# A change to a kernel

A Trainium2 kernel in Tile. Each change is traced through the code before it is run; then its result is given, and at the end why.

## The inputs

From the reference program:

~~~python
D_MODEL = 2048
BATCH = 1
SEQ = 256
DEPTH = 1
A_HEADS = 8
A_HEAD_DIM = 128
A_WIDTH = A_HEADS * A_HEAD_DIM
MOBA_BLOCK = 256
MOBA_TOPK = 3
MOBA_QBLOCK = 64
R_HEADS = 4
R_QK_DIM = 256
R_V_DIM = 512
R_QK_WIDTH = R_HEADS * R_QK_DIM
R_V_WIDTH = R_HEADS * R_V_DIM
R_CHUNK = 256
_FF_RAW = -(-8 * D_MODEL // 3)
D_FF = -(-_FF_RAW // 256) * 256
EPS = 1e-6
SEQ_ALIGN = 256
kernel_name = "moba_retention_gated_hybrid"
_drawn_inputs = setup_inputs
def setup_inputs(seed: int = 0) -> dict:
    key = jax.random.key(seed)
    ks = jax.random.split(key, 12)
    _, in_cols = _split_points()
    f32 = jnp.float32
    def w(k, shape, fan_in):
        return jax.random.normal(k, shape, f32) * (fan_in ** -0.5)
    def gain(k, shape):
        return 1.0 + 0.02 * jax.random.normal(k, shape, f32)
    return {
        "x": jax.random.normal(ks[0], (BATCH, SEQ, D_MODEL), f32),
        "w_in": w(ks[1], (DEPTH, D_MODEL, in_cols), D_MODEL),
        "w_o_attn": w(ks[2], (DEPTH, A_WIDTH, D_MODEL), A_WIDTH),
        "w_o_ret": w(ks[3], (DEPTH, R_V_WIDTH, D_MODEL), R_V_WIDTH),
        "w_out": w(ks[4], (DEPTH, D_MODEL, D_MODEL), D_MODEL),
        "q_norm": gain(ks[5], (DEPTH, A_HEAD_DIM)),
        "k_norm": gain(ks[6], (DEPTH, A_HEAD_DIM)),
        "norm_mix": gain(ks[7], (DEPTH, D_MODEL)),
        "norm_ffn": gain(ks[8], (DEPTH, D_MODEL)),
        "w_ffn_in": w(ks[9], (DEPTH, D_MODEL, 2 * D_FF), D_MODEL),
        "w_ffn_out": w(ks[10], (DEPTH, D_FF, D_MODEL), D_FF),
    }
def setup_inputs(seed=0):
    import zlib
    import numpy as np
    out = dict(_drawn_inputs(seed))
    spreads = {}
    factors = {'q_norm': 8.0, 'k_norm': 8.0, 'norm_mix': 3.675, 'norm_ffn': 4.09}
    for name, (base, spread) in spreads.items():
        noise = np.random.default_rng([zlib.crc32(name.encode()), seed]).standard_normal(out[name].shape)
        drawn = base * np.exp(spread * noise) if base else spread * noise
        out[name] = __import__('jax').numpy.asarray(drawn.astype(out[name].dtype))
    for name, factor in factors.items():
        out[name] = (out[name] * factor).astype(out[name].dtype)
    return out
~~~

## The kernel

This version passes the check below.

~~~python
import math
from contextlib import ExitStack
import concourse.bass as bass
import concourse.tile as tile
from concourse import mybir
from concourse._compat import with_exitstack
from concourse.masks import make_identity
F32 = mybir.dt.float32
F32R = mybir.dt.float32r
AF = mybir.ActivationFunctionType
ALU = mybir.AluOpType
AX = mybir.AxisListType
PSUM = bass.MemoryType.PSUM
P = 128
S = 256
NB = S // P
D = 2048
NK = D // P
NC = 512
AH, AD = 8, 128
RH, RD, RV = 4, 256, 512
FF = 5632
NJ = FF // NC
NF = FF // P
EPS = 1e-6
FAR = 1e30
LOAD_KT = 4
FIRST = 4
WARM = 9
SPLIT_KT = 2
LOAD_AHEAD = 8
SPLIT_AHEAD = 3
@with_exitstack
def hybrid_layer_kernel(ctx, tc, xt, x, w_in, w_oa, w_or, w_out, qg, kg, gm, gf, w_fi, w_fo, out):
    nc = tc.nc
    const = ctx.enter_context(tc.tile_pool(name="const", bufs=1))
    big = ctx.enter_context(tc.tile_pool(name="big", bufs=1))
    wp = ctx.enter_context(tc.tile_pool(name="wp", bufs=1))
    ep = ctx.enter_context(tc.tile_pool(name="ep", bufs=1))
    sp = ctx.enter_context(tc.tile_pool(name="sp", bufs=1))
    ps = ctx.enter_context(tc.tile_pool(name="ps", bufs=1, space=PSUM))
    count = [0]
    def nm(s):
        count[0] += 1
        return f"{s}_{count[0]}"
    def unit(dt=F32R, shape=(P, 2048)):
        return big.tile(list(shape), dt, tag="u", bufs=14, name=nm("u"))
    def pair():
        return ep.tile([P, NB, NC], F32, tag="e", bufs=6, name=nm("e"))
    def small(w):
        return sp.tile([P, w], F32, tag="s", bufs=24, name=nm("s"))
    def bank():
        return ps.tile([P, NC], F32, tag="sd", bufs=4, name=nm("sd"))
    def split(hi, lo, src, scale=None):
        if scale is None:
            nc.scalar.activation(hi, src, AF.Copy)
            nc.vector.tensor_tensor(lo, src, hi, op=ALU.subtract)
        else:
            nc.scalar.activation(hi, src, AF.Copy, scale=scale)
            nc.vector.scalar_tensor_tensor(lo, src, scale, hi, op0=ALU.mult, op1=ALU.subtract)
    def mm3(o, lhs, rhs, start=True, stop=True):
        (lh, ll), (rh, rl) = lhs, rhs
        nc.tensor.matmul(o, lh, rh, start=start, stop=False)
        nc.tensor.matmul(o, lh, rl, start=False, stop=False)
        nc.tensor.matmul(o, ll, rh, start=False, stop=stop)
    def rsqrt(a, w):
        r = small(w)
        t = small(w)
        nc.scalar.activation(r, a, AF.Sqrt)
        nc.vector.reciprocal(r, r)
        nc.vector.tensor_tensor(t, r, r, op=ALU.mult)
        nc.vector.tensor_tensor(t, t, a, op=ALU.mult)
        nc.vector.tensor_scalar(t, t, -0.5, 1.5, op0=ALU.mult, op1=ALU.add)
        nc.vector.tensor_tensor(r, r, t, op=ALU.mult)
        return r
    chunks = []
    groups = []
    def add_chunk(w, cols, kts, lhs, evac, before=None):
        ci = len(chunks)
        chunks.append(dict(w=w, cols=cols, kts=kts, lhs=lhs, evac=evac, before=before))
        j = 0
        while j < len(kts):
            n = 1 if ci == 0 and j < FIRST else SPLIT_KT
            i = j - j % LOAD_KT
            groups.append(dict(c=ci, first=(j == 0), last=(j + n >= len(kts)), load=i, off=j - i, n=n, j=j))
            j += n
    raws = {}
    def emit_load(g):
        G = groups[g]
        C = chunks[G["c"]]
        key = (G["c"], G["load"])
        if key in raws:
            return
        kts = C["kts"][G["load"]:G["load"] + LOAD_KT]
        t = wp.tile([P, LOAD_KT, NC], F32, tag="raw", bufs=3, name=nm("raw"))
        step = groups[g]["n"] if G["c"] == 0 else LOAD_KT
        for k in range(0, len(kts), step):
            kk = kts[k:k + step]
            n = len(kk)
            c0 = 0
            for a, ln in C["cols"]:
                src = C["w"][kk[0] * P:(kk[0] + n) * P, a:a + ln].rearrange("(k p) n -> p k n", p=P)
                nc.sync.dma_start(t[:, k:k + n, c0:c0 + ln], src)
                c0 += ln
            if G["c"] == 0:
                load_xt(G["load"] + k, n)
        raws[key] = t
    parts = {}
    def emit_split(g):
        G = groups[g]
        t = raws[(G["c"], G["load"])]
        hi = wp.tile([P, SPLIT_KT, NC], F32R, tag="hi", bufs=SPLIT_AHEAD + 1, name=nm("wh"))
        lo = wp.tile([P, SPLIT_KT, NC], F32R, tag="lo", bufs=SPLIT_AHEAD + 1, name=nm("wl"))
        n = G["n"]
        split(hi[:, 0:n, :], lo[:, 0:n, :], t[:, G["off"]:G["off"] + n, :])
        parts[g] = (hi, lo)
    acc = {}
    def emit_mm(g):
        G = groups[g]
        C = chunks[G["c"]]
        if G["first"]:
            acc[G["c"]] = [ps.tile([P, NC], F32, tag="pm", bufs=4, name=nm("pm")) for _ in range(NB)]
        hi, lo = parts.pop(g)
        n = G["n"]
        for b in range(NB):
            o = acc[G["c"]][b]
            bs = slice(b * P, (b + 1) * P)
            for i in range(n):
                lh, ll = C["lhs"](C["kts"][G["j"] + i])
                mm3(o, (lh[:, bs], ll[:, bs]), (hi[:, i, :], lo[:, i, :]),
                    start=G["first"] and i == 0, stop=G["last"] and i == n - 1)
    jobs = []
    now = [0]
    def later(d, fn, *a):
        count[0] += 1
        jobs.append((now[0] + d, count[0], fn, a))
    def run_jobs(upto):
        while True:
            due = [j for j in jobs if j[0] <= upto]
            if not due:
                return
            j = min(due, key=lambda j: j[:2])
            jobs.remove(j)
            j[2](*j[3])
    g_mix = const.tile([P, NK], F32, name="g_mix")
    g_ffn = const.tile([P, NK], F32, name="g_ffn")
    nc.gpsimd.dma_start(g_mix, gm)
    zero = const.tile([P, NC], mybir.dt.bfloat16, name="zero")
    nc.vector.memset(zero, 0.0)
    warm = small(4)
    nc.scalar.activation(warm, zero[:, 0:4], AF.Copy)
    wb = bank()
    for _ in range(WARM):
        nc.tensor.matmul(wb, zero[:, 0:P], zero, start=True, stop=True)
    xtv = xt.rearrange("p (k s) -> p k s", s=S)
    hT = [(unit(shape=(P, 8, S)), unit(shape=(P, 8, S))) for _ in range(2)]
    xraw = {}
    def load_xt(kt, n):
        if kt % 4 == 0:
            xraw[kt // 4] = pair().rearrange("p b (k s) -> p (b k) s", s=S)
        nc.sync.dma_start(xraw[kt // 4][:, kt % 4:kt % 4 + n, :], xtv[:, kt:kt + n, :])
    def split_xt(kt):
        h, l = hT[kt // 8]
        split(h[:, kt % 8, :], l[:, kt % 8, :], xraw[kt // 4][:, kt % 4, :], scale=g_mix[:, kt:kt + 1])
    def lhs_h(kt):
        h, l = hT[kt // 8]
        return h[:, kt % 8, :], l[:, kt % 8, :]
    ident = const.tile([P, P], F32, name="ident")
    rel = const.tile([P, 3 * P], F32, name="rel")
    dec = const.tile([P, RH, S], F32, name="dec")
    gqk = const.tile([P, 2], F32, name="gqk")
    rstd = const.tile([P, NB], F32, name="rstd")
    rstd_q = const.tile([P, NB], F32, name="rstd_q")
    rstd_n = const.tile([P, NB], F32, name="rstd_n")
    rstd_c = const.tile([P, NB], F32, name="rstd_c")
    rstd2 = const.tile([P, NB], F32, name="rstd2")
    ss = const.tile([P, NB], F32, name="ss")
    ss2 = const.tile([P, NB, 4], F32, name="ss2")
    def build_consts():
        nc.gpsimd.dma_start(g_ffn, gf)
        nc.gpsimd.dma_start(gqk[:, 0:1], qg)
        nc.gpsimd.dma_start(gqk[:, 1:2], kg)
        make_identity(nc, ident)
        nc.gpsimd.iota(rel[:, 0:P], pattern=[[-1, P]], base=0, channel_multiplier=1, allow_small_or_imprecise_dtypes=True)
        nc.gpsimd.iota(rel[:, P:3 * P], pattern=[[-1, 2 * P]], base=P, channel_multiplier=1, allow_small_or_imprecise_dtypes=True)
        nc.gpsimd.affine_select(out=rel[:, 0:P], in_=rel[:, 0:P], compare_op=ALU.is_ge, fill=FAR, base=0,
                                pattern=[[-1, P]], channel_multiplier=1)
        nc.gpsimd.affine_select(out=rel[:, P:3 * P], in_=rel[:, P:3 * P], compare_op=ALU.is_ge, fill=FAR, base=P,
                                pattern=[[-1, 2 * P]], channel_multiplier=1)
        d = pair()[:, 0, 0:S]
        nc.gpsimd.iota(d, pattern=[[1, S]], base=0, channel_multiplier=-1, allow_small_or_imprecise_dtypes=True)
        for h in range(RH):
            nc.scalar.activation(dec[:, h, :], d, AF.Exp, scale=math.log(1.0 - 2.0 ** (-5.0 - h)))
            nc.gpsimd.affine_select(out=dec[:, h, :], in_=dec[:, h, :], compare_op=ALU.is_ge, fill=0.0, base=0,
                                    pattern=[[1, S]], channel_multiplier=-1)
    xrow = {}
    def load_x():
        for b in range(NB):
            xrow[b] = unit(F32)
            nc.sync.dma_start(xrow[b], x[b * P:(b + 1) * P, :])
    def stats():
        for b in range(NB):
            t = unit(F32)
            nc.scalar.activation(t, xrow[b], AF.Square, accum_out=ss[:, b:b + 1])
        a = small(NB)
        nc.vector.tensor_scalar(a, ss, 1.0 / D, EPS, op0=ALU.mult, op1=ALU.add)
        r = rsqrt(a, NB)
        nc.vector.tensor_copy(rstd, r)
        nc.vector.tensor_scalar(rstd_q, r, AD ** -0.5, None, op0=ALU.mult)
        nc.vector.tensor_tensor(rstd_n, r, r, op=ALU.mult)
        nc.vector.tensor_scalar(rstd_c, rstd_n, RD ** -0.5, None, op0=ALU.mult)
        nc.vector.tensor_scalar(rstd_n, rstd_n, 1.0 / AD, None, op0=ALU.mult)
        xrow.clear()
        nc.gpsimd.tensor_tensor(gqk[:, 0:1], gqk[:, 0:1], gqk[:, 1:2], op=ALU.mult)
    def split4(hi, lo, src, scale, i):
        k = slice(2 * i, 2 * i + 2)
        if isinstance(scale, list):
            for j in (2 * i, 2 * i + 1):
                split(hi[:, j, :], lo[:, j, :], src[:, j, :], scale[j])
        else:
            split(hi[:, k, :], lo[:, k, :], src[:, k, :], scale)
    def transposed(d, tok, hi, lo, scale=None):
        raw = pair().rearrange("p b (k s) -> p (b k) s", s=S)
        for f in range(4):
            later(d + f, transposed_rows, tok, raw, f)
        for i in range(2):
            later(d + 4 + i, split4, hi, lo, raw, scale, i)
    def transposed_rows(tok, raw, f):
        o = raw[f * 32:(f + 1) * 32].rearrange("p k (b q t) -> p b k q t", b=NB, t=32)
        for q in range(4):
            i = tok[q * 32:(q + 1) * 32].rearrange("p b (k f) -> p b k f", f=P)
            nc.vector.transpose(o[:, :, :, q, :], i[:, :, :, f * 32:(f + 1) * 32])
    oaT = [unit(shape=(P, AH, S)) for _ in range(2)]
    def lhs_oa(kt):
        return oaT[0][:, kt, :], oaT[1][:, kt, :]
    att = {}
    def ev_qk(a, is_k):
        def f(pm):
            A = att.setdefault(a, {})
            tok = pair()
            ssq = small(NB * 4)
            for b in range(NB):
                nc.scalar.activation(tok[:, b, :], pm[b], AF.Copy)
            q2 = pair()
            nc.vector.tensor_tensor(q2, tok, tok, op=ALU.mult)
            nc.vector.tensor_reduce(ssq, q2.rearrange("p b (h d) -> p (b h) d", d=AD), axis=AX.X, op=ALU.add)
            for b in range(NB):
                nc.vector.tensor_scalar(ssq[:, b * 4:(b + 1) * 4], ssq[:, b * 4:(b + 1) * 4],
                                        rstd_n[:, b:b + 1], EPS, op0=ALU.mult, op1=ALU.add)
            r = rsqrt(ssq, NB * 4)
            rr = sp.tile([P, NB * 4], F32, tag="rr", bufs=4, name=nm("rr"))
            for b in range(NB):
                nc.vector.tensor_scalar(rr[:, b * 4:(b + 1) * 4], r[:, b * 4:(b + 1) * 4],
                                        (rstd if is_k else rstd_q)[:, b:b + 1], None, op0=ALU.mult)
            if is_k:
                t3 = tok.rearrange("p b (h d) -> p (b h) d", d=AD)
                nc.vector.tensor_tensor(t3, t3, rr.unsqueeze(2).to_broadcast([P, NB * 4, AD]), op=ALU.mult)
            else:
                A["rq"] = rr
            u = unit(shape=(P, 2, 4, S))
            A["k" if is_k else "q"] = u
            transposed(3 if is_k else 2, tok, u[:, 0], u[:, 1], gqk[:, 0:1] if is_k else None)
        return f
    def ev_va(a):
        def f(pm):
            A = att[a]
            u = unit(shape=(P, 2, NB, NC))
            for b in range(NB):
                split(u[:, 0, b, :], u[:, 1, b, :], pm[b], rstd[:, b:b + 1])
            A["v"] = u
            for h in range(4):
                later(2 + 2 * h, att_scores, a, h)
        return f
    def att_scores(a, h):
        A = att[a]
        hh = a * 4 + h
        e = pair()
        bias = e[:, 0, 0:3 * P]
        nc.gpsimd.tensor_scalar(bias, rel, -(0.5 ** (hh + 1)), None, op0=ALU.mult)
        q, k = A["q"], A["k"]
        t = bank()
        for b in range(NB):
            o = t[:, b * P:b * P + (b + 1) * P]
            mm3(o, (q[:, 0, h, b * P:(b + 1) * P], q[:, 1, h, b * P:(b + 1) * P]),
                (k[:, 0, h, 0:(b + 1) * P], k[:, 1, h, 0:(b + 1) * P]))
        p = e[:, 1, 0:3 * P]
        mx = small(2)
        sm = small(2)
        for b in range(NB):
            c = slice(b * P, b * P + (b + 1) * P)
            nc.vector.scalar_tensor_tensor(p[:, c], t[:, c], A["rq"][:, b * 4 + h:b * 4 + h + 1], bias[:, c],
                                           op0=ALU.mult, op1=ALU.add)
            nc.vector.tensor_reduce(mx[:, b:b + 1], p[:, c], axis=AX.X, op=ALU.max)
        nc.vector.tensor_scalar(mx, mx, -1.0, None, op0=ALU.mult)
        for b in range(NB):
            c = slice(b * P, b * P + (b + 1) * P)
            nc.scalar.activation(p[:, c], p[:, c], AF.Exp, bias=mx[:, b:b + 1], accum_out=sm[:, b:b + 1])
        nc.vector.reciprocal(sm, sm)
        for b in range(NB):
            c = slice(b * P, b * P + (b + 1) * P)
            nc.vector.tensor_scalar(p[:, c], p[:, c], sm[:, b:b + 1], None, op0=ALU.mult)
        later(4, att_t, a, h, p)
    def att_t(a, h, p):
        t = bank()
        for i, c in enumerate((0, 1, 2)):
            nc.tensor.transpose(t[:, i * P:(i + 1) * P], p[:, c * P:(c + 1) * P], ident)
        pt = [sp.tile([P, 3 * P], F32R, tag="pt", bufs=4, name=nm("pt")) for _ in range(2)]
        split(pt[0], pt[1], t[:, 0:3 * P])
        later(2, att_pv, a, h, pt)
    def att_pv(a, h, pt):
        v = att[a]["v"]
        hs = slice(h * AD, (h + 1) * AD)
        t = bank()
        mm3(t[:, 0:S], (v[:, 0, 0, hs], v[:, 1, 0, hs]), (pt[0][:, 0:S], pt[1][:, 0:S]), stop=False)
        mm3(t[:, P:S], (v[:, 0, 1, hs], v[:, 1, 1, hs]), (pt[0][:, S:3 * P], pt[1][:, S:3 * P]), start=False)
        hh = a * 4 + h
        split(oaT[0][:, hh, :], oaT[1][:, hh, :], t[:, 0:S])
    orT = {}
    def lhs_or(kt):
        h, l = orT[kt // 8]
        return h[:, kt % 8, :], l[:, kt % 8, :]
    ret = {}
    def ev_rqk(h):
        def f(pm):
            R = ret.setdefault(h, {})
            tok = pair()
            for b in range(NB):
                nc.scalar.activation(tok[:, b, :], pm[b], AF.Copy)
            u = unit(shape=(P, 2, 4, S))
            R["qk"] = u
            transposed(2, tok, u[:, 0], u[:, 1])
        return f
    def ev_rv(h):
        def f(pm):
            R = ret[h]
            u = unit(shape=(P, 2, NB, NC))
            for b in range(NB):
                split(u[:, 0, b, :], u[:, 1, b, :], pm[b])
            R["v"] = u
            later(1, ret_inner, h)
        return f
    def ret_inner(h):
        u = ret[h]["qk"]
        t = bank()
        for j in range(NB):
            o = t[:, 0:S] if j == 0 else t[:, S:S + P]
            for d in range(2):
                mm3(o, (u[:, 0, 2 + d, j * P:(j + 1) * P], u[:, 1, 2 + d, j * P:(j + 1) * P]),
                    (u[:, 0, d, j * P:S], u[:, 1, d, j * P:S]), start=(d == 0), stop=(d == 1))
        p = pair()[:, 0, 0:3 * P]
        for j in range(NB):
            c = slice(0, S) if j == 0 else slice(S, S + P)
            nc.vector.scalar_tensor_tensor(p[:, c], t[:, c], rstd_c[:, j:j + 1], dec[:, h, 0:S - j * P],
                                           op0=ALU.mult, op1=ALU.mult)
        pt = [sp.tile([P, 3 * P], F32R, tag="pt", bufs=4, name=nm("pt")) for _ in range(2)]
        split(pt[0], pt[1], p)
        later(2, ret_out, h, pt)
    def ret_out(h, pt):
        v = ret[h]["v"]
        y = pair()
        st = small(NB * 6)
        mv = sp.tile([P, NB, 2], F32, tag="mv", bufs=4, name=nm("mv"))
        for b in range(NB):
            t = bank()
            for j in range(b + 1):
                c = slice(b * P, (b + 1) * P) if j == 0 else slice(S, S + P)
                mm3(t, (pt[0][:, c], pt[1][:, c]), (v[:, 0, j, :], v[:, 1, j, :]), start=(j == 0), stop=(j == b))
            e = y[:, b, :]
            nc.scalar.activation(e, t, AF.Copy, scale=rstd[:, b:b + 1])
            nc.vector.bn_stats(st[:, b * 6:(b + 1) * 6], e)
            nc.vector.bn_aggr(mv[:, b, :], st[:, b * 6:(b + 1) * 6])
        va = small(NB)
        nc.vector.tensor_scalar(va, mv[:, :, 1], EPS, None, op0=ALU.add)
        r = rsqrt(va, NB)
        for b in range(NB):
            nc.vector.tensor_scalar(y[:, b, :], y[:, b, :], mv[:, b, 0:1], r[:, b:b + 1], op0=ALU.subtract, op1=ALU.mult)
        ret[h]["y"] = y
    def ev_gr(h):
        def f(pm):
            y = ret[h]["y"]
            t = pair()
            for b in range(NB):
                nc.scalar.activation(t[:, b, :], pm[b], AF.Silu, scale=rstd[:, b:b + 1])
            nc.vector.tensor_tensor(y, y, t, op=ALU.mult)
            if h % 2 == 0:
                orT[h // 2] = [unit(shape=(P, 8, S)) for _ in range(2)]
            hi, lo = orT[h // 2]
            k = slice(h % 2 * 4, h % 2 * 4 + 4)
            transposed(2, y, hi[:, k, :], lo[:, k, :])
        return f
    gates = {}
    def ev_gate(n, which):
        def f(pm):
            t = pair()
            for b in range(NB):
                nc.scalar.activation(t[:, b, :], pm[b], AF.Sigmoid, scale=rstd[:, b:b + 1])
            gates[n, which] = t
        return f
    def ev_o(n, which):
        def f(pm):
            t = gates[n, which]
            for b in range(NB):
                nc.vector.tensor_tensor(t[:, b, :], pm[b], t[:, b, :], op=ALU.mult)
            if which == "r":
                ta = gates.pop((n, "a"))
                gates.pop((n, "r"))
                nc.vector.tensor_tensor(t, t, ta, op=ALU.add)
                if n % 2 == 0:
                    mT[n // 2] = [unit(shape=(P, 8, S)) for _ in range(2)]
                hi, lo = mT[n // 2]
                k = slice(n % 2 * 4, n % 2 * 4 + 4)
                transposed(0 if n == 3 else 2, t, hi[:, k, :], lo[:, k, :])
        return f
    mT = {}
    def lhs_m(kt):
        h, l = mT[kt // 8]
        return h[:, kt % 8, :], l[:, kt % 8, :]
    x1T = {}
    x1 = {}
    def before_out():
        for i in range(2):
            x1[i] = unit(F32, (P, NB, 2 * NC))
            nc.sync.dma_start(x1[i], x[:, i * 2 * NC:(i + 1) * 2 * NC].rearrange("(b p) n -> p b n", p=P))
    def x1_cols(n):
        return x1[n // 2][:, :, n % 2 * NC:(n % 2 + 1) * NC]
    def ev_out(n):
        def f(pm):
            xc = x1_cols(n)
            t = pair()
            for b in range(NB):
                nc.vector.tensor_tensor(xc[:, b, :], pm[b], xc[:, b, :], op=ALU.add)
                nc.scalar.activation(t[:, b, :], xc[:, b, :], AF.Square, accum_out=ss2[:, b, n:n + 1])
            if n % 2 == 0:
                x1T[n // 2] = [unit(shape=(P, 8, S)) for _ in range(2)]
            hi, lo = x1T[n // 2]
            k = slice(n % 2 * 4, n % 2 * 4 + 4)
            transposed(0 if n == 3 else 2, xc, hi[:, k, :], lo[:, k, :], [g_ffn[:, n * 4 + j:n * 4 + j + 1] for j in range(4)])
            if n == 3:
                a = small(NB)
                nc.vector.tensor_reduce(a, ss2, axis=AX.X, op=ALU.add)
                nc.vector.tensor_scalar(a, a, 1.0 / D, EPS, op0=ALU.mult, op1=ALU.add)
                r = rsqrt(a, NB)
                nc.vector.tensor_copy(rstd2, r)
        return f
    def lhs_x1(kt):
        h, l = x1T[kt // 8]
        return h[:, kt % 8, :], l[:, kt % 8, :]
    hid = {}
    sil = {}
    def ev_g(j):
        def f(pm):
            t = pair()
            for b in range(NB):
                nc.scalar.activation(t[:, b, :], pm[b], AF.Silu, scale=rstd2[:, b:b + 1])
            sil[j] = t
        return f
    def ev_u(j):
        def f(pm):
            t = sil.pop(j)
            for b in range(NB):
                nc.vector.scalar_tensor_tensor(t[:, b, :], pm[b], rstd2[:, b:b + 1], t[:, b, :], op0=ALU.mult, op1=ALU.mult)
            if j % 2 == 0:
                hid[j // 2] = [unit(shape=(P, 8, S)) for _ in range(2)]
            hi, lo = hid[j // 2]
            k = slice(j % 2 * 4, j % 2 * 4 + 4)
            transposed(2, t, hi[:, k, :], lo[:, k, :])
        return f
    def lhs_hid(kt):
        h, l = hid[kt // 8]
        return h[:, kt % 8, :], l[:, kt % 8, :]
    def ev_fo(n, final):
        def f(pm):
            xc = x1_cols(n)
            t = pair() if final else xc
            for b in range(NB):
                nc.vector.tensor_tensor(t[:, b, :], pm[b], xc[:, b, :], op=ALU.add)
                if final:
                    nc.sync.dma_start(out[b * P:(b + 1) * P, n * NC:(n + 1) * NC], t[:, b, :])
        return f
    K = list(range(NK))
    one = lambda a: [(a, NC)]
    for a in range(2):
        add_chunk(w_in, one(a * NC), K, lhs_h, ev_qk(a, False))
        add_chunk(w_in, one(1024 + a * NC), K, lhs_h, ev_qk(a, True))
        add_chunk(w_in, one(2048 + a * NC), K, lhs_h, ev_va(a))
    for h in range(RH):
        add_chunk(w_in, [(3072 + h * RD, RD), (4096 + h * RD, RD)], K, lhs_h, ev_rqk(h))
        add_chunk(w_in, one(5120 + h * RV), K, lhs_h, ev_rv(h))
        add_chunk(w_in, one(7168 + h * RV), K, lhs_h, ev_gr(h))
    for n in range(4):
        add_chunk(w_in, one(9216 + n * NC), K, lhs_h, ev_gate(n, "a"))
        add_chunk(w_in, one(11264 + n * NC), K, lhs_h, ev_gate(n, "r"))
        add_chunk(w_oa, one(n * NC), list(range(AH)), lhs_oa, ev_o(n, "a"))
        add_chunk(w_or, one(n * NC), K, lhs_or, ev_o(n, "r"))
    for n in range(4):
        add_chunk(w_out, one(n * NC), K, lhs_m, ev_out(n), before=before_out if n == 0 else None)
    HALF = 6
    for j0, j1 in ((0, HALF), (HALF, NJ)):
        for j in range(j0, j1):
            add_chunk(w_fi, one(j * NC), K, lhs_x1, ev_g(j))
            add_chunk(w_fi, one(FF + j * NC), K, lhs_x1, ev_u(j))
        for n in range(4):
            add_chunk(w_fo, one(n * NC), list(range(4 * j0, 4 * j1)), lhs_hid, ev_fo(n, j1 == NJ))
    NG = len(groups)
    for g in range(NG + SPLIT_AHEAD):
        for gg in range(g, min(g + LOAD_AHEAD, NG)):
            emit_load(gg)
        if g < NG and groups[g]["c"] == 0:
            for i in range(groups[g]["n"]):
                split_xt(groups[g]["j"] + i)
        if g == 5:
            build_consts()
        if g == 7:
            load_x()
        if g == 11:
            stats()
        if g < NG:
            emit_split(g)
        m = g - SPLIT_AHEAD
        if m < 0:
            continue
        now[0] = m
        G = groups[m]
        C = chunks[G["c"]]
        if G["first"] and C["before"]:
            C["before"]()
        emit_mm(m)
        if G["last"]:
            C["evac"](acc.pop(G["c"]))
        run_jobs(m)
    assert not jobs
def kernel(x, w_in, w_o_attn, w_o_ret, w_out, q_norm, k_norm, norm_mix, norm_ffn, w_ffn_in, w_ffn_out):
    import numpy as np
    import concourse.bacc as bacc
    from concourse.bass_utils import run_bass_kernel_spmd
    c = np.ascontiguousarray
    x2 = np.asarray(x)[0]
    arrays = {
        "xt": c(x2.T.reshape(NK, P, S).transpose(1, 0, 2).reshape(P, NK * S)),
        "x": c(x2),
        "w_in": c(np.asarray(w_in)[0]),
        "w_oa": c(np.asarray(w_o_attn)[0]),
        "w_or": c(np.asarray(w_o_ret)[0]),
        "w_out": c(np.asarray(w_out)[0]),
        "qg": c(np.asarray(q_norm).reshape(AD, 1)),
        "kg": c(np.asarray(k_norm).reshape(AD, 1)),
        "gm": c(np.asarray(norm_mix).reshape(NK, P).T),
        "gf": c(np.asarray(norm_ffn).reshape(NK, P).T),
        "w_fi": c(np.asarray(w_ffn_in)[0]),
        "w_fo": c(np.asarray(w_ffn_out)[0]),
    }
    nc = bacc.Bacc("TRN2", target_bir_lowering=False, num_devices=1)
    args = [nc.dram_tensor(f"in_{k}", a.shape, mybir.dt.from_np(a.dtype), kind="ExternalInput").ap()
            for k, a in arrays.items()]
    args.append(nc.dram_tensor("out_0", (S, D), F32, kind="ExternalOutput").ap())
    with tile.TileContext(nc) as tc:
        hybrid_layer_kernel(tc, *args)
    r = run_bass_kernel_spmd(nc, [{f"in_{k}": a for k, a in arrays.items()}], core_ids=[0])
    return r.results[0]["out_0"].reshape(1, S, D)
~~~

## The check

Each version is built for the chip and then run in the instruction-level simulator with its race detector on. The run must end, and the outputs must be finite and agree with the reference within bounds. A version can fail by a data race, a semaphore race, a deadlock, NaN or inf, wrong values, a read of memory that it has not written, or a refusal by the build. The simulator fills memory that was never written with NaN and refuses most reads of bytes that still belong to an earlier tile. Tile gives a tile its slot at its first write; tiles of one tag take their slots in the order in which the code first writes them, while other ready work may be reordered; a deadlock over slots is found when the kernel is built. The race detector takes semaphore waits and drains, with what follows from them, as order. Queue order serves between TensorE's matmuls and transposes, except in the row-tile case below; on another engine it does not order a compute instruction's write after an earlier compute instruction's read, whatever the distance. It also counts as data races, when nothing orders them, two engines on one PSUM bank and 32-partition quadrant, reads included; two matmuls from different row tiles of one tiling mode into one bank and quadrant; and two Pool instructions in which different Q7 cores both read or both write the same 16 partitions, the cores being counted from each operand's start partition. A wait on an engine's compute instruction covers its earlier compute instructions. Most reads of SBUF or PSUM bytes last written under another tensor's name are refused, padding included.

## Change 1, to the kernel above

~~~diff
--- before.py
+++ after.py
@@ -25,6 +25,8 @@
 EPS = 1e-6
 FAR = 1e30
 LOAD_KT = 4
+PARTS = (3, 3, 3, 2)
+PLAIN = (1, 3, 5, 7, 9)
 FIRST = 4
 WARM = 9
 SPLIT_KT = 2
@@ -38,6 +40,8 @@
     wp = ctx.enter_context(tc.tile_pool(name="wp", bufs=1))
     ep = ctx.enter_context(tc.tile_pool(name="ep", bufs=1))
     sp = ctx.enter_context(tc.tile_pool(name="sp", bufs=1))
+    att_scope = ExitStack()
+    at = att_scope.enter_context(tc.tile_pool(name="at", bufs=1))
     ps = ctx.enter_context(tc.tile_pool(name="ps", bufs=1, space=PSUM))
     count = [0]
     def nm(s):
@@ -46,7 +50,7 @@
     def unit(dt=F32R, shape=(P, 2048)):
         return big.tile(list(shape), dt, tag="u", bufs=14, name=nm("u"))
     def pair():
-        return ep.tile([P, NB, NC], F32, tag="e", bufs=6, name=nm("e"))
+        return ep.tile([P, NB, NC], F32, tag="e", bufs=5, name=nm("e"))
     def small(w):
         return sp.tile([P, w], F32, tag="s", bufs=24, name=nm("s"))
     def bank():
@@ -73,62 +77,137 @@
         nc.vector.tensor_scalar(t, t, -0.5, 1.5, op0=ALU.mult, op1=ALU.add)
         nc.vector.tensor_tensor(r, r, t, op=ALU.mult)
         return r
-    chunks = []
     groups = []
-    def add_chunk(w, cols, kts, lhs, evac, before=None):
-        ci = len(chunks)
-        chunks.append(dict(w=w, cols=cols, kts=kts, lhs=lhs, evac=evac, before=before))
+    raws = {}
+    def raw_tile(key):
+        raws[key] = wp.tile([P, LOAD_KT, NC], F32, tag="raw", bufs=3, name=nm("raw"))
+        return raws[key]
+    def wparts():
+        return [wp.tile([P, SPLIT_KT, NC], F32R, tag=x, bufs=SPLIT_AHEAD + 1, name=nm("w" + x)) for x in ("hi", "lo")]
+    def rows(w, kts, a, ln):
+        return w[kts[0] * P:(kts[0] + len(kts)) * P, a:a + ln].rearrange("(k p) n -> p k n", p=P)
+    def plain(w, cols, kts, lhs, evac, before=None):
+        ci = nm("c")
+        st = {}
+        begin = not groups
+        out_groups = []
+        def load(i):
+            if (ci, i) in raws:
+                return
+            t = raw_tile((ci, i))
+            step = 1 if begin and i < FIRST else SPLIT_KT if begin else LOAD_KT
+            n_all = len(kts[i:i + LOAD_KT])
+            for k in range(0, n_all, step):
+                kk = kts[i + k:i + min(k + step, n_all)]
+                c0 = 0
+                for a, ln in cols:
+                    nc.sync.dma_start(t[:, k:k + len(kk), c0:c0 + ln], rows(w, kk, a, ln))
+                    c0 += ln
+                if begin:
+                    load_xt(kk[0], len(kk))
+        def split_(j, n):
+            if begin:
+                for k in range(n):
+                    split_xt(j + k)
+            hi, lo = st[j] = wparts()
+            o = j % LOAD_KT
+            split(hi[:, 0:n, :], lo[:, 0:n, :], raws[ci, j - o][:, o:o + n, :])
+        def mm(j, n):
+            if j == 0:
+                if before:
+                    before()
+                st["acc"] = [ps.tile([P, NC], F32, tag="pm", bufs=4, name=nm("pm")) for _ in range(NB)]
+            hi, lo = st.pop(j)
+            for b in range(NB):
+                bs = slice(b * P, (b + 1) * P)
+                for i in range(n):
+                    lh, ll = lhs(kts[j + i])
+                    mm3(st["acc"][b], (lh[:, bs], ll[:, bs]), (hi[:, i, :], lo[:, i, :]),
+                        start=j + i == 0, stop=j + i == len(kts) - 1)
+            if j + n == len(kts):
+                evac(st.pop("acc"))
         j = 0
         while j < len(kts):
-            n = 1 if ci == 0 and j < FIRST else SPLIT_KT
-            i = j - j % LOAD_KT
-            groups.append(dict(c=ci, first=(j == 0), last=(j + n >= len(kts)), load=i, off=j - i, n=n, j=j))
+            n = 1 if begin and j < FIRST else SPLIT_KT
+            out_groups.append((lambda i=j - j % LOAD_KT: load(i), lambda j=j, n=n: split_(j, n), lambda j=j, n=n: mm(j, n)))
             j += n
-    raws = {}
-    def emit_load(g):
-        G = groups[g]
-        C = chunks[G["c"]]
-        key = (G["c"], G["load"])
-        if key in raws:
-            return
-        kts = C["kts"][G["load"]:G["load"] + LOAD_KT]
-        t = wp.tile([P, LOAD_KT, NC], F32, tag="raw", bufs=3, name=nm("raw"))
-        step = groups[g]["n"] if G["c"] == 0 else LOAD_KT
-        for k in range(0, len(kts), step):
-            kk = kts[k:k + step]
-            n = len(kk)
-            c0 = 0
-            for a, ln in C["cols"]:
-                src = C["w"][kk[0] * P:(kk[0] + n) * P, a:a + ln].rearrange("(k p) n -> p k n", p=P)
-                nc.sync.dma_start(t[:, k:k + n, c0:c0 + ln], src)
-                c0 += ln
-            if G["c"] == 0:
-                load_xt(G["load"] + k, n)
-        raws[key] = t
-    parts = {}
-    def emit_split(g):
-        G = groups[g]
-        t = raws[(G["c"], G["load"])]
-        hi = wp.tile([P, SPLIT_KT, NC], F32R, tag="hi", bufs=SPLIT_AHEAD + 1, name=nm("wh"))
-        lo = wp.tile([P, SPLIT_KT, NC], F32R, tag="lo", bufs=SPLIT_AHEAD + 1, name=nm("wl"))
-        n = G["n"]
-        split(hi[:, 0:n, :], lo[:, 0:n, :], t[:, G["off"]:G["off"] + n, :])
-        parts[g] = (hi, lo)
-    acc = {}
-    def emit_mm(g):
-        G = groups[g]
-        C = chunks[G["c"]]
-        if G["first"]:
-            acc[G["c"]] = [ps.tile([P, NC], F32, tag="pm", bufs=4, name=nm("pm")) for _ in range(NB)]
-        hi, lo = parts.pop(g)
-        n = G["n"]
-        for b in range(NB):
-            o = acc[G["c"]][b]
-            bs = slice(b * P, (b + 1) * P)
-            for i in range(n):
-                lh, ll = C["lhs"](C["kts"][G["j"] + i])
-                mm3(o, (lh[:, bs], ll[:, bs]), (hi[:, i, :], lo[:, i, :]),
-                    start=G["first"] and i == 0, stop=G["last"] and i == n - 1)
+        return out_groups
+    def strassen(w, ca, cb, evac):
+        ci = nm("c")
+        st = {}
+        k1 = lambda kk: kk // 2 * 4 + kk % 2
+        out_groups = []
+        def sd():
+            return ps.tile([P, NC], F32, tag="sd", bufs=4, name=nm("sd"))
+        def pm():
+            return ps.tile([P, NC], F32, tag="pm", bufs=4, name=nm("pm"))
+        def first_load(i):
+            if (ci, i) in raws:
+                return
+            t = raw_tile((ci, i))
+            for n in range(2):
+                nc.sync.dma_start(t[:, 2 * n:2 * n + 2, :], rows(w, [k1(4 * i + 2 * n), 0], ca, NC))
+        def first_split(i, n):
+            hi, lo = st["f", i, n] = wparts()
+            split(hi, lo, raws[ci, i][:, 2 * n:2 * n + 2, :])
+        def first_mm(i, n):
+            if i == 0 and n == 0:
+                st["P"] = pm()
+            hi, lo = st.pop(("f", i, n))
+            for k in range(2):
+                kk = 4 * i + 2 * n + k
+                mm3(st["P"], lhs_s("A11", kk), (hi[:, k, :], lo[:, k, :]), start=kk == 0, stop=kk == NK // 2 - 1)
+            if i == 1 and n == 1:
+                st["c"] = pair()
+                nc.scalar.activation(st["c"][:, 0, :], st.pop("P"), AF.Copy)
+        def load(kk):
+            if (ci, "m", kk) in raws:
+                return
+            t = raw_tile((ci, "m", kk))
+            for slots, c in ((slice(0, 4, 3), ca), (slice(1, 3), cb)):
+                r = k1(kk) * P
+                nc.sync.dma_start(t[:, slots, :], w[r:r + 3 * P, c:c + NC].rearrange("(k p) n -> p k n", p=P)[:, 0:3:2, :])
+        def split_(kk, g):
+            t = raws[ci, "m", kk]
+            hi, lo = st[kk, g] = wparts()
+            if g == 0:
+                nc.vector.tensor_tensor(t[:, 0:2, :], t[:, 0:3:2, :], t[:, 1:2, :].to_broadcast([P, 2, NC]), op=ALU.add)
+                split(hi, lo, t[:, 2:4, :])
+            elif g == 1:
+                split(hi, lo, t[:, 0:2, :])
+                nc.vector.tensor_tensor(t[:, 0, :], t[:, 0, :], t[:, 2, :], op=ALU.add)
+                nc.vector.tensor_tensor(t[:, 1, :], t[:, 0, :], t[:, 3, :], op=ALU.add)
+            else:
+                split(hi, lo, t[:, 0:2, :])
+        def mm(kk, g):
+            if kk == 0 and g == 0:
+                for x in "YTWZ":
+                    st[x] = sd()
+                for x in "XV":
+                    st[x] = pm()
+            hi, lo = st.pop((kk, g))
+            todo = ((("S4", "T"), ("A12", "Y")), (("S1", "W"), ("S3", "V")), (("S2", "X"), ("A22", "Z")))[g]
+            for i, (a, x) in enumerate(todo):
+                mm3(st[x], lhs_s(a, kk), (hi[:, i, :], lo[:, i, :]), start=kk == 0, stop=kk == NK // 2 - 1)
+            if kk == NK // 2 - 1 and g == 2:
+                evac(st)
+        for i in range(2):
+            for n in range(2):
+                out_groups.append((lambda i=i: first_load(i), lambda i=i, n=n: first_split(i, n), lambda i=i, n=n: first_mm(i, n)))
+        for kk in range(NK // 2):
+            for g in range(3):
+                out_groups.append((lambda kk=kk: load(kk), lambda kk=kk, g=g: split_(kk, g), lambda kk=kk, g=g: mm(kk, g)))
+        return out_groups
+    def mixed(a, b, lead, tail):
+        r = b[:lead]
+        k = 0
+        b, end = b[lead:len(b) - tail], b[len(b) - tail:]
+        for i, g in enumerate(a):
+            r.append(g)
+            while k < len(b) and (k + 1) * len(a) <= (i + 1) * len(b):
+                r.append(b[k])
+                k += 1
+        return r + b[k:] + end
     jobs = []
     now = [0]
     def later(d, fn, *a):
@@ -165,9 +244,9 @@
     def lhs_h(kt):
         h, l = hT[kt // 8]
         return h[:, kt % 8, :], l[:, kt % 8, :]
-    ident = const.tile([P, P], F32, name="ident")
-    rel = const.tile([P, 3 * P], F32, name="rel")
-    dec = const.tile([P, RH, S], F32, name="dec")
+    ident = at.tile([P, P], F32, name="ident")
+    rel = at.tile([P, 3 * P], F32, name="rel")
+    dec = at.tile([P, RH, S], F32, name="dec")
     gqk = const.tile([P, 2], F32, name="gqk")
     rstd = const.tile([P, NB], F32, name="rstd")
     rstd_q = const.tile([P, NB], F32, name="rstd_q")
@@ -219,12 +298,26 @@
                 split(hi[:, j, :], lo[:, j, :], src[:, j, :], scale[j])
         else:
             split(hi[:, k, :], lo[:, k, :], src[:, k, :], scale)
-    def transposed(d, tok, hi, lo, scale=None):
+    def transposed(d, tok, hi, lo, scale=None, sums=None):
         raw = pair().rearrange("p b (k s) -> p (b k) s", s=S)
         for f in range(4):
             later(d + f, transposed_rows, tok, raw, f)
+        if sums is not None:
+            later(d + 4, sum_forms, raw, scale, *sums)
+            scale = None
         for i in range(2):
             later(d + 4 + i, split4, hi, lo, raw, scale, i)
+    def sum_forms(raw, scale, hi, lo):
+        for k in range(4):
+            nc.scalar.activation(raw[:, k, :], raw[:, k, :], AF.Copy, scale=scale[k])
+        f = pair().rearrange("p b (f k s) -> p (b f) k s", f=2, s=P)
+        a11, a21 = raw[:, 0:2, 0:P], raw[:, 0:2, P:S]
+        a12, a22 = raw[:, 2:4, 0:P], raw[:, 2:4, P:S]
+        nc.vector.tensor_tensor(f[:, 0], a21, a22, op=ALU.subtract)
+        nc.vector.tensor_tensor(f[:, 2], a11, a21, op=ALU.subtract)
+        nc.vector.tensor_tensor(f[:, 1], f[:, 0], a11, op=ALU.subtract)
+        nc.vector.tensor_tensor(f[:, 3], f[:, 1], a12, op=ALU.add)
+        split(hi, lo, f)
     def transposed_rows(tok, raw, f):
         o = raw[f * 32:(f + 1) * 32].rearrange("p k (b q t) -> p b k q t", b=NB, t=32)
         for q in range(4):
@@ -304,7 +397,7 @@
         t = bank()
         for i, c in enumerate((0, 1, 2)):
             nc.tensor.transpose(t[:, i * P:(i + 1) * P], p[:, c * P:(c + 1) * P], ident)
-        pt = [sp.tile([P, 3 * P], F32R, tag="pt", bufs=4, name=nm("pt")) for _ in range(2)]
+        pt = [at.tile([P, 3 * P], F32R, tag="pt", bufs=4, name=nm("pt")) for _ in range(2)]
         split(pt[0], pt[1], t[:, 0:3 * P])
         later(2, att_pv, a, h, pt)
     def att_pv(a, h, pt):
@@ -352,7 +445,7 @@
             c = slice(0, S) if j == 0 else slice(S, S + P)
             nc.vector.scalar_tensor_tensor(p[:, c], t[:, c], rstd_c[:, j:j + 1], dec[:, h, 0:S - j * P],
                                            op0=ALU.mult, op1=ALU.mult)
-        pt = [sp.tile([P, 3 * P], F32R, tag="pt", bufs=4, name=nm("pt")) for _ in range(2)]
+        pt = [at.tile([P, 3 * P], F32R, tag="pt", bufs=4, name=nm("pt")) for _ in range(2)]
         split(pt[0], pt[1], p)
         later(2, ret_out, h, pt)
     def ret_out(h, pt):
@@ -434,7 +527,10 @@
                 x1T[n // 2] = [unit(shape=(P, 8, S)) for _ in range(2)]
             hi, lo = x1T[n // 2]
             k = slice(n % 2 * 4, n % 2 * 4 + 4)
-            transposed(0 if n == 3 else 2, xc, hi[:, k, :], lo[:, k, :], [g_ffn[:, n * 4 + j:n * 4 + j + 1] for j in range(4)])
+            if n % 2 == 0:
+                sT[n // 2] = [unit(shape=(P, 2, 4, 2, P)) for _ in range(2)]
+            transposed(0 if n == 3 else 2, xc, hi[:, k, :], lo[:, k, :], [g_ffn[:, n * 4 + j:n * 4 + j + 1] for j in range(4)],
+                       sums=[t[:, n % 2] for t in sT[n // 2]])
             if n == 3:
                 a = small(NB)
                 nc.vector.tensor_reduce(a, ss2, axis=AX.X, op=ALU.add)
@@ -445,7 +541,14 @@
     def lhs_x1(kt):
         h, l = x1T[kt // 8]
         return h[:, kt % 8, :], l[:, kt % 8, :]
+    sT = {}
+    def lhs_s(which, kk):
+        if which[0] == "S":
+            return [t[:, kk // 2 % 2, int(which[1]) - 1, kk % 2, :] for t in sT[kk // 4]]
+        b, h = int(which[1]) - 1, int(which[2]) - 1
+        return [t[:, b * P:(b + 1) * P] for t in lhs_x1(kk // 2 * 4 + 2 * h + kk % 2)]
     hid = {}
+    extra = []
     sil = {}
     def ev_g(j):
         def f(pm):
@@ -459,15 +562,34 @@
             t = sil.pop(j)
             for b in range(NB):
                 nc.vector.scalar_tensor_tensor(t[:, b, :], pm[b], rstd2[:, b:b + 1], t[:, b, :], op0=ALU.mult, op1=ALU.mult)
-            if j % 2 == 0:
-                hid[j // 2] = [unit(shape=(P, 8, S)) for _ in range(2)]
-            hi, lo = hid[j // 2]
-            k = slice(j % 2 * 4, j % 2 * 4 + 4)
-            transposed(2, t, hi[:, k, :], lo[:, k, :])
+            hidden(j, t)
+        return f
+    def hidden(j, t):
+        if j % 3 == 2:
+            hid[j] = extra[0].tile([P, 2, 4, S], F32R, tag="h", bufs=2, name=nm("h"))
+        else:
+            hid[j] = unit(shape=(P, 2, 4, S))
+        transposed(2, t, hid[j][:, 0], hid[j][:, 1])
+    def ev_gu(j):
+        def f(st):
+            c = st["c"]
+            sl = pair()
+            h = pair()
+            nc.vector.tensor_tensor(c[:, 1, :], st["X"], c[:, 0, :], op=ALU.add)
+            nc.vector.tensor_tensor(sl[:, 0, :], st["Y"], c[:, 0, :], op=ALU.add)
+            nc.scalar.activation(sl[:, 0, :], sl[:, 0, :], AF.Silu, scale=rstd2[:, 0:1])
+            nc.vector.tensor_tensor(h[:, 1, :], st["V"], c[:, 1, :], op=ALU.add)
+            nc.vector.tensor_tensor(c[:, 1, :], st["W"], c[:, 1, :], op=ALU.subtract)
+            nc.vector.tensor_tensor(sl[:, 1, :], st["Z"], h[:, 1, :], op=ALU.add)
+            nc.scalar.activation(sl[:, 1, :], sl[:, 1, :], AF.Silu, scale=rstd2[:, 1:2])
+            nc.vector.tensor_tensor(h[:, 0, :], st["T"], c[:, 1, :], op=ALU.add)
+            nc.vector.tensor_tensor(h[:, 1, :], st["W"], h[:, 1, :], op=ALU.subtract)
+            for b in range(NB):
+                nc.vector.scalar_tensor_tensor(h[:, b, :], h[:, b, :], rstd2[:, b:b + 1], sl[:, b, :], op0=ALU.mult, op1=ALU.mult)
+            hidden(j, h)
         return f
     def lhs_hid(kt):
-        h, l = hid[kt // 8]
-        return h[:, kt % 8, :], l[:, kt % 8, :]
+        return hid[kt // 4][:, 0, kt % 4, :], hid[kt // 4][:, 1, kt % 4, :]
     def ev_fo(n, final):
         def f(pm):
             xc = x1_cols(n)
@@ -480,34 +602,39 @@
     K = list(range(NK))
     one = lambda a: [(a, NC)]
     for a in range(2):
-        add_chunk(w_in, one(a * NC), K, lhs_h, ev_qk(a, False))
-        add_chunk(w_in, one(1024 + a * NC), K, lhs_h, ev_qk(a, True))
-        add_chunk(w_in, one(2048 + a * NC), K, lhs_h, ev_va(a))
+        groups += plain(w_in, one(a * NC), K, lhs_h, ev_qk(a, False))
+        groups += plain(w_in, one(1024 + a * NC), K, lhs_h, ev_qk(a, True))
+        groups += plain(w_in, one(2048 + a * NC), K, lhs_h, ev_va(a))
     for h in range(RH):
-        add_chunk(w_in, [(3072 + h * RD, RD), (4096 + h * RD, RD)], K, lhs_h, ev_rqk(h))
-        add_chunk(w_in, one(5120 + h * RV), K, lhs_h, ev_rv(h))
-        add_chunk(w_in, one(7168 + h * RV), K, lhs_h, ev_gr(h))
+        groups += plain(w_in, [(3072 + h * RD, RD), (4096 + h * RD, RD)], K, lhs_h, ev_rqk(h))
+        groups += plain(w_in, one(5120 + h * RV), K, lhs_h, ev_rv(h))
+        groups += plain(w_in, one(7168 + h * RV), K, lhs_h, ev_gr(h))
     for n in range(4):
-        add_chunk(w_in, one(9216 + n * NC), K, lhs_h, ev_gate(n, "a"))
-        add_chunk(w_in, one(11264 + n * NC), K, lhs_h, ev_gate(n, "r"))
-        add_chunk(w_oa, one(n * NC), list(range(AH)), lhs_oa, ev_o(n, "a"))
-        add_chunk(w_or, one(n * NC), K, lhs_or, ev_o(n, "r"))
+        groups += plain(w_in, one(9216 + n * NC), K, lhs_h, ev_gate(n, "a"))
+        groups += plain(w_in, one(11264 + n * NC), K, lhs_h, ev_gate(n, "r"))
+        groups += plain(w_oa, one(n * NC), list(range(AH)), lhs_oa, ev_o(n, "a"))
+        groups += plain(w_or, one(n * NC), K, lhs_or, ev_o(n, "r"))
     for n in range(4):
-        add_chunk(w_out, one(n * NC), K, lhs_m, ev_out(n), before=before_out if n == 0 else None)
-    HALF = 6
-    for j0, j1 in ((0, HALF), (HALF, NJ)):
-        for j in range(j0, j1):
-            add_chunk(w_fi, one(j * NC), K, lhs_x1, ev_g(j))
-            add_chunk(w_fi, one(FF + j * NC), K, lhs_x1, ev_u(j))
+        groups += plain(w_out, one(n * NC), K, lhs_m, ev_out(n), before=before_out if n == 0 else None)
+    n_mix = len(groups)
+    j0 = 0
+    fo = []
+    for p in PARTS + (0,):
+        heavy, light = [], []
+        for j in range(j0, j0 + p):
+            if j in PLAIN:
+                light += plain(w_fi, one(j * NC), K, lhs_x1, ev_g(j)) + plain(w_fi, one(FF + j * NC), K, lhs_x1, ev_u(j))
+            else:
+                heavy += strassen(w_fi, j * NC, FF + j * NC, ev_gu(j))
+        groups += mixed(heavy, light + fo, 8 if j0 == 0 else 0, 8 if j0 + p == NJ and p else 0)
+        fo = []
         for n in range(4):
-            add_chunk(w_fo, one(n * NC), list(range(4 * j0, 4 * j1)), lhs_hid, ev_fo(n, j1 == NJ))
+            fo += plain(w_fo, one(n * NC), list(range(4 * j0, 4 * (j0 + p))), lhs_hid, ev_fo(n, j0 + p == NJ))
+        j0 += p
     NG = len(groups)
     for g in range(NG + SPLIT_AHEAD):
         for gg in range(g, min(g + LOAD_AHEAD, NG)):
-            emit_load(gg)
-        if g < NG and groups[g]["c"] == 0:
-            for i in range(groups[g]["n"]):
-                split_xt(groups[g]["j"] + i)
+            groups[gg][0]()
         if g == 5:
             build_consts()
         if g == 7:
@@ -515,18 +642,15 @@
         if g == 11:
             stats()
         if g < NG:
-            emit_split(g)
+            groups[g][1]()
         m = g - SPLIT_AHEAD
         if m < 0:
             continue
         now[0] = m
-        G = groups[m]
-        C = chunks[G["c"]]
-        if G["first"] and C["before"]:
-            C["before"]()
-        emit_mm(m)
-        if G["last"]:
-            C["evac"](acc.pop(G["c"]))
+        if m == n_mix - 8:
+            att_scope.close()
+            extra.append(ctx.enter_context(tc.tile_pool(name="extra", bufs=1)))
+        groups[m][2]()
         run_jobs(m)
     assert not jobs
 def kernel(x, w_in, w_o_attn, w_o_ret, w_out, q_norm, k_norm, norm_mix, norm_ffn, w_ffn_in, w_ffn_out):
~~~

### Trace

1. Hunks in order.
 - Constants `PARTS`, `PLAIN`.
 - New SBUF pool `at` under its own `att_scope`.
 - Tag `e` goes from 6 to 5 buffers.
 - `add_chunk` and `emit_*` become `plain` closures (load, split, mm). New `strassen` uses tags `raw`, `hi`/`lo`, `sd` x4 and `pm` x3. New `mixed` interleaves group lists.
 - `ident`, `rel`, `dec` and `pt` move to `at`.
 - `transposed` gains `sums`; new `sum_forms` writes the `sT` units.
 - New `ev_gu` and `hidden`; `hid` is now per j, and j%3==2 goes to pool `extra`.
 - The FFN is scheduled in four parts; `at` is closed at `m == n_mix - 8`.

2. SBUF space, bytes per partition (limit about 208 KiB = 212992).
 - `u` 14*8192=114688; `e` 5*4096=20480; `raw` 3*8192=24576; `hi`+`lo` 8*4096=32768.
 - `s` 24*64=1536; `rr` and `mv` 256; const about 1408 (`zero` 1024, the gains 128, `ss2` 32, seven small tiles at 32).
 - Base: 195712. `at` is 512+1536+4096+4*1536=12288. `extra` is 2*8192=16384, total 212096.
 - The old kernel held 195712+4096+12288, also 212096. It fits equally.

3. Closing `at`. `n_mix-8` is the first group of the last w_out chunk. The last `dec`, `pt` and `ident` uses are `ret_inner`, `ret_out` and `att_t` jobs, all at most a few groups after retention chunks, dozens of groups earlier. `at` is the topmost open SBUF pool; `ps` above it is PSUM. `extra` is first written by the split of `hid[2]`, after the release.

4. `plain` against the old chunk. `begin` is true only while `groups` is empty. Steps are 1 for load 0 and 2 for loads 4, 8, 12, as before. `split_xt` now runs inside the split closure, before the matmul of that group, which is three trips later. Lambdas bind `i`, `j`, `n` by default arguments. FFN kts lengths 12 and 8 are multiples of 4. In the p=0 part the `plain` calls get an empty kts and make no groups.

5. Strassen operands. `k1(kk)=kk//2*4+kk%2`: 0,1,4,5,8,9,12,13. `load` takes rows k1 and k1+2 by `[:, 0:3:2, :]`; the last row tile is 15, in bounds. Slots: 0=B11, 3=B21, 1=B12, 2=B22. A halves are kt 4n,4n+1 against 4n+2,4n+3, matching `raw[:, 0:2]` and `raw[:, 2:4]` in `sum_forms`.

6. Is the in-place add at g=0 safe? Output slots 0,1; in0 slots 0,2; in1 is slot 1 twice. Trip 0 writes slot 0 = B11+B12. Trip 1 writes slot 1 = B22+B12, each element read at the position where it is written and never needed afterwards. VectorE's split-in-half port order belongs to single-source modes; the Trainium skill's "VectorE: DVE Perf Modes" gives fp32 `tensor_tensor` only 1x, so the element order holds. After g=1: slot 0 = B11+B12+B22, slot 1 = that plus B21. These writes follow the splits in code, and Tile tracks those dependencies.

7. Algebra. S1=A21-A22, S2=S1-A11, S3=A11-A21, S4=S2+A12. P=A11B11, Y=A12B21, T=S4·B22, W=S1(B11+B12), V=S3(B22+B12), X=S2(B11+B12+B22), Z=A22·(all four).
 - `sl0`=Y+P=C11.
 - `sl1`=Z+X+P+V: A21 gets B11, A22 gets B21, A11 cancels. C21.
 - `h0`=T+W-X-P: A12B22 + A11B12, the rest cancels. C12.
 - `h1`=W-X-P-V: A21B12 + A22B22. C22.
 Gate and up columns and the `rstd2` columns per token block agree. Each VectorE add has one PSUM input.

8. `sum_forms`. It is queued at d+4 with a lower count than `split4`, so raw is scaled before both splits, and `scale = None` prevents a second scaling. `f` is [P,4,2,128], the shape of `t[:, n%2]`. `lhs_s` indexes n%2 as `kk//2%2`, then form, then `kk%2`. All four forms are written before the split.

9. PSUM slots. Middle phase: `sd` holds Y,T,W,Z. `pm` holds X,V plus two plain accumulators, 4 of 4. P is copied to `c` before X or V is first written, so P+2 is 3. No `bank()` job remains in the FFN. Each output has its own bank and its own start flag, so interleaved accumulation does not clear a neighbour's bits.

10. Units, 14 slots. Out phase: mT 4 + x1 2 + x1T 4 + sT 4 = 14. FFN: 10 fixed, leaving 4. Parts 1 and 2 hold hid 0,1,3,4. fo of part 1 ends inside part 2, so 6,7 replace 0,1; then 9,10 replace 3,4. `extra`: 2 and 5, then 8 after 2 is read out. Gate phase: hT 4 + oaT 2 + orT 4 + mT 4 = 14, as before.

11. Pairs, five slots: could a first write wait on later code?
 - Start: four xraw and `d`; `tok` waits on xraw[0], already consumed by group 3.
 - Attention: tok, q2 and two scores is 4; then h3 replaces q2.
 - `ev_gu`: c, sl, h plus at most two light pairs (t and its raw) is 5.
 - After it: h, its raw and the next c (at least 4 groups later), plus two light, is 5. The next light `sil` is at least 8 groups behind, after raw's end at +7. Never 6.

12. `raw`, three slots under mixing. At a split, at most one heavy and one light raw are open, and loads follow first-use order, so the third slot always serves. `hi`/`lo` stay one pair per group, four live.

13. Readiness of operands.
 - w_out n=3 splits run at +4,+5; the first FFN group reading kt 12 is at +7. sT is ready at +4, strassen starts at +9 because lead is 8.
 - Part 4: heavy 28, b 32 mixed, tail 8. hid[10]'s splits at +7 precede the final fo groups at +9 or later. Part 1's hid[2] waits behind 32 light groups before its fo reads it.
 - fo order: parts 1 to 3 update x1 in place, the last adds into `t` and stores. The jobs list is empty at the end.

14. Weighing. No fault was found. The riskiest accesses are the in-place broadcast add, closed by the 1x element order, and the exact 5-of-5 pair count, closed by the 8-group spacing of light evacuations. The forecast is a pass.

Verdict before the run: it passes the check (chance of passing: 85 in 100).

### Result

The version passed the check.

## Why change 1 passed

A near version read memory that it had not written, or went out of bounds:

~~~text
RuntimeError: Attempt to read data for sbuf tensor u_1229_6227 (id: 921) accessed memory that's potentially conflicting with
  - u_677_3113 (line 51, id: 474)
~~~

From that version to this one (the hunks that bear on the fault; 3 others are left out):

~~~diff
--- before.py
+++ after.py
@@ -198,7 +199,8 @@
                 out_groups.append((lambda kk=kk: load(kk), lambda kk=kk, g=g: split_(kk, g), lambda kk=kk, g=g: mm(kk, g)))
         return out_groups
-    def mixed(a, b):
-        r = []
+    def mixed(a, b, lead, tail):
+        r = b[:lead]
         k = 0
+        b, end = b[lead:len(b) - tail], b[len(b) - tail:]
         for i, g in enumerate(a):
             r.append(g)
@@ -206,5 +208,5 @@
                 r.append(b[k])
                 k += 1
-        return r + b[k:]
+        return r + b[k:] + end
     jobs = []
     now = [0]
@@ -619,5 +621,5 @@
     fo = []
     for p in PARTS + (0,):
-        heavy, light = [], list(fo)
+        heavy, light = [], []
         for j in range(j0, j0 + p):
             if j in PLAIN:
@@ -625,5 +627,5 @@
             else:
                 heavy += strassen(w_fi, j * NC, FF + j * NC, ev_gu(j))
-        groups += mixed(heavy, light)
+        groups += mixed(heavy, light + fo, 8 if j0 == 0 else 0, 8 if j0 + p == NJ and p else 0)
         fo = []
         for n in range(4):
~~~

The weakest place is the handover from `w_out` to the FFN. Call the last `w_out` group L. `transposed(0 if n == 3 else 2, ...)` queues the `split4` writes of x1T for kt 12, 13 at L+4 and kt 14, 15 at L+5, and `groups[m][2]()` runs before `run_jobs(m)`.

The near version's `mixed(heavy, light)` put the four first groups of `strassen` at L+1 to L+4. The fourth reads `lhs_s("A11", kk)` for kk 6, 7, which is kt 12, 13, at L+4, before that trip's jobs write them. The unit already had its slot, since n=2 had filled its first half; the other half still held an older unit. That fits the message about `u_1229_6227` and `u_677_3113`; that this is x1T[1] is likely, as the message does not name the operand.

Now `r = b[:lead]` with lead 8 puts one plain chunk first. It reads kt 12 at L+7 and kt 14 at L+8, and `strassen` starts at L+9.

The tail of 8 does the same for hid[10]. With the last heavy group at H, its splits run at H+6 and H+7. The near order would read kt 40 at H+5 (not run); now it is H+13.

The deciding rule comes from the code and the checker: a value must be written in code order before its read.

On a chip. No chip run of this version is shown, and a pass in the simulator leaves that open.

The trace in hindsight. The forecast was right. Step 13 decided it: splits at +4 and +5, the first read of kt 12 at +7, `strassen` from +9, and the `hid[10]` splits at +7 before the final fo groups. The recounts agree: 212096 bytes in step 2, 14 units in step 10, and 32 light groups ahead of the fo reads in step 13. The result settles the doubts over the exact five pairs and the nearly full SBUF, and the one over the in-place add for the simulator only. No step rested on left-out lines.

To carry over. When matmul groups are reordered around delayed jobs, compare the trip of each job that writes an operand with the trip of its first reader at every phase boundary, remembering that a trip's matmuls are issued before its jobs.
